# A change to a kernel

A Trainium2 kernel in Tile. Each change is traced through the code before it is run; then its result is given, and at the end why.

## The inputs

From the reference program:

~~~python
D_MODEL = 1024
BATCH = 1
SEQ = 1024
DEPTH = 1
DEC_BATCH = 1
DEC_SEQ = 32
PAST_LEN = 512
CHUNK = 64
HEAD_DIM = 64
ATT_WIDTH = D_MODEL // 2
N_HEADS = ATT_WIDTH // HEAD_DIM
N_KV_HEADS = N_HEADS // 2
GQA_GROUP = N_HEADS // N_KV_HEADS
ROT_DIM = HEAD_DIM // 4
ROPE_THETA = 500000.0
IDX_HEADS = 8
IDX_DIM = 64
TOPK_MAX = 256
RWKV_WIDTH = D_MODEL - ATT_WIDTH
RWKV_HEADS = RWKV_WIDTH // HEAD_DIM
W_LORA = 32
A_LORA = 32
G_LORA = 96
SHIFT_WIDTH = 3 * RWKV_WIDTH + W_LORA + A_LORA + G_LORA
PROJ_WIDTH = N_HEADS * HEAD_DIM + 2 * N_KV_HEADS * HEAD_DIM + IDX_HEADS * IDX_DIM + IDX_DIM + IDX_HEADS + SHIFT_WIDTH
D_FF = 4 * D_MODEL
NORM_EPS = 1e-6
GN_EPS = 64e-5
L2_EPS = 1e-12
kernel_name = 'hybrid_dsa_rwkv7_stream_step'
_drawn_inputs = setup_inputs
def setup_inputs(seed: int = 0) -> dict:
    key = jax.random.key(seed)
    ks = iter(jax.random.split(key, 40))
    def nrm(shape, scale):
        return jax.random.normal(next(ks), shape, jnp.float32) * scale
    L = DEPTH
    return {
        'x_prompt': nrm((BATCH, SEQ, D_MODEL), 1.0),
        'x_sample': nrm((DEC_BATCH, DEC_SEQ, D_MODEL), 1.0),
        'cache_k': nrm((L, DEC_BATCH, PAST_LEN, N_KV_HEADS, HEAD_DIM), 1.0),
        'cache_v': nrm((L, DEC_BATCH, PAST_LEN, N_KV_HEADS, HEAD_DIM), 1.0),
        'cache_kidx': nrm((L, DEC_BATCH, PAST_LEN, IDX_DIM), 1.0),
        'state_wkv': nrm((L, DEC_BATCH, RWKV_HEADS, HEAD_DIM, HEAD_DIM), 0.3),
        'state_shift': nrm((L, DEC_BATCH, 1, SHIFT_WIDTH), 1.0),
        'norm_mix': 1.0 + nrm((L, D_MODEL), 0.02),
        'w_in': nrm((L, D_MODEL, PROJ_WIDTH), D_MODEL ** -0.5),
        'q_gain': 1.0 + nrm((L, HEAD_DIM), 0.02),
        'k_gain': 1.0 + nrm((L, HEAD_DIM), 0.02),
        'kidx_ln_g': 1.0 + nrm((L, IDX_DIM), 0.02),
        'kidx_ln_b': nrm((L, IDX_DIM), 0.02),
        'mu_shift': jax.random.uniform(next(ks), (L, SHIFT_WIDTH), jnp.float32),
        'w0': nrm((L, RWKV_WIDTH), 0.5),
        'w2': nrm((L, W_LORA, RWKV_WIDTH), 0.5 * W_LORA ** -0.5),
        'a0': nrm((L, RWKV_WIDTH), 0.1),
        'a2': nrm((L, A_LORA, RWKV_WIDTH), 0.5 * A_LORA ** -0.5),
        'g2': nrm((L, G_LORA, RWKV_WIDTH), G_LORA ** -0.5),
        'k_k': 0.85 + nrm((L, RWKV_WIDTH), 0.05),
        'k_a': 1.0 + nrm((L, RWKV_WIDTH), 0.05),
        'r_k': nrm((L, RWKV_HEADS, HEAD_DIM), 0.1),
        'ln_x_g': 1.0 + nrm((L, RWKV_WIDTH), 0.02),
        'ln_x_b': nrm((L, RWKV_WIDTH), 0.02),
        'w_out': nrm((L, D_MODEL, D_MODEL), D_MODEL ** -0.5),
        'norm_ffn': 1.0 + nrm((L, D_MODEL), 0.02),
        'w_ff1': nrm((L, D_MODEL, D_FF), D_MODEL ** -0.5),
        'w_ff2': nrm((L, D_FF, D_MODEL), D_FF ** -0.5),
    }
def setup_inputs(seed=0):
    import zlib
    import numpy as np
    out = dict(_drawn_inputs(seed))
    spreads = {}
    factors = {'q_gain': 33.895,
     'kidx_ln_g': 2.737,
     'kidx_ln_b': 3.117,
     'k_k': 25.26,
     'ln_x_g': 7.378,
     'ln_x_b': 7.515,
     'norm_ffn': 3.21}
    for name, (base, spread) in spreads.items():
        noise = np.random.default_rng([zlib.crc32(name.encode()), seed]).standard_normal(out[name].shape)
        drawn = base * np.exp(spread * noise) if base else spread * noise
        out[name] = jnp.asarray(drawn.astype(out[name].dtype))
    for name, factor in factors.items():
        out[name] = (out[name] * factor).astype(out[name].dtype)
    return out
~~~

## The kernel

This version passes the check below. Parts that the changes do not touch are left out, as marked.

~~~python
import numpy as np
T=1056
OUTSHAPES={'y_prompt':(1024,1024),'y_sample':(32,1024),'k_prompt':(1024,256),'v_prompt':(1024,256),'kidx_prompt':(1024,64),
 'wkv_prompt':(8,64,64),'shift_prompt':(1696,),'k_sample':(32,256),'v_sample':(32,256),'kidx_sample':(32,64),'wkv_sample':(8,64,64),'shift_sample':(1696,)}
RAW=['w0','a0','x_prompt','x_sample','cache_k','cache_v','cache_kidx','state_wkv','w_in','w2','a2','g2','w_out','w_ff1','w_ff2']
def rope():
    inv=np.float32(500000.0)**(-np.arange(0,16,2,dtype=np.float32)/np.float32(16))
    pos=np.concatenate([np.arange(1024),512+np.arange(32),np.zeros(96)]).astype(np.float32)
    ang=(pos[:,None]*inv[None,:]).astype(np.float32)
    c=np.cos(ang.astype(np.float64)).astype(np.float32); s=np.sin(ang.astype(np.float64)).astype(np.float32)
    r=np.stack([np.concatenate([c,c],1),np.concatenate([-s,s],1)])
    return np.ascontiguousarray(r.reshape(2,9,128,16).transpose(0,2,1,3))
def gmask():
    s=np.arange(64)
    m=np.zeros((128,128),np.float32)
    m[:64,:64]=s[:,None]<s[None]; m[64:,:64]=m[:64,:64]
    m[:64,64:]=s[:,None]<=s[None]; m[64:,64:]=m[:64,64:]
    return m
def col(v,n=128):
    return np.ascontiguousarray(np.asarray(v).reshape(-1,128).T)
def padc(v):
    o=np.zeros((128,1),np.float32); o[:len(v),0]=v; return o
def shiftcols(v):
    return np.concatenate([padc(v[1536:1600]),padc(v[1600:1696])]+[padc(v[g*512+hp*128:g*512+hp*128+128]) for hp in range(4) for g in range(3)],1)
def pvec(I):
    f=lambda n:I[n][0]
    cols=[col(f('norm_mix')),col(f('norm_ffn')),
          shiftcols(f('mu_shift')),shiftcols(I['state_shift'][0,0,0]),
          col(f('w0')),col(f('a0')),col(f('k_k')),col(f('k_a')),col(f('r_k').reshape(-1)),col(f('ln_x_g')),col(f('ln_x_b'))]
    return np.ascontiguousarray(np.concatenate(cols,1).astype(np.float32))
def pack(I):
    A={n:np.ascontiguousarray(I[n]) for n in RAW}
# ... lines 33 to 39 left out
    A['eye16']=np.tile(np.eye(16,dtype=np.float32).reshape(1,256),(128,1))
# ... lines 41 to 52 left out
AF = mybir.ActivationFunctionType
ALU = mybir.AluOpType
AX = mybir.AxisListType
PSUM = bass.MemoryType.PSUM
DRAM = bass.MemoryType.DRAM
FMAX = 3.4028234663852886e38
BIG = 3.0e38
T = 1056
NT = 9
D = 1024
DEC = -0.5 * float(np.exp(-0.5))
TB = [(0, 352), (352, 352), (704, 352)]
ZB = [(1536, 64), (1600, 96)] + [(g * 512 + hp * 128, 128) for hp in range(4) for g in range(3)]
def rows_of(t):
    return 128 if t < 8 else 32
def keys_of(t):
    return 128 * (t + 1) if t < 8 else 544
class K:
    pass
def runs(o):
    r = []
    for a, n in o:
        if r and r[-1][0] + r[-1][1] == a:
            r[-1] = (r[-1][0], r[-1][1] + n)
        else:
            r.append((a, n))
    return r
def flat(a):
    return a.rearrange("p a b -> p (a b)")
def load_consts(S):
    nc, cp, I = S.nc, S.cp, S.I
    S.ident = cp.tile([128, 128], F32, name="ident")
    S.pv = cp.tile([128, I["pvec"].shape[1]], F32, name="pv")
    S.mhalf = cp.tile([128, 32], F32, name="mhalf")
    nc.gpsimd.memset(S.mhalf, -0.5)
    S.shl = cp.tile([128, 2, 14], F32, name="shl")
def shift_rows(S, rp, ps):
    nc, O = S.nc, S.O
    p = ps.tile([128, 512], F32, name="pr", bufs=PRB)
    nc.tensor.transpose(p[:28, :128], S.shl.rearrange("p a b -> p (a b)"), S.ident)
    so = S.rs.tile([28, 128], F32, name="tmp", bufs=2)
    nc.scalar.copy(so, p[:28, :128])
    for s, o in enumerate((O["shift_prompt"], O["shift_sample"])):
        nc.sync.dma_start(o[0:1536].rearrange("(a b) -> a b", a=12), so[s * 14:s * 14 + 12])
        nc.sync.dma_start(o[1536:1600].rearrange("(a b) -> a b", a=1), so[s * 14 + 12:s * 14 + 13, 0:64])
        nc.sync.dma_start(o[1600:1696].rearrange("(a b) -> a b", a=1), so[s * 14 + 13:s * 14 + 14, 0:96])
def rsqrt_small(S, out, in_, n):
    S.nc.gpsimd.tensor_tensor(out, in_, S.mhalf[:in_.shape[0], :n], op=ALU.pow)
def rms_rows(S, pool, x, xj, gbc, out, r):
    nc = S.nc
    ss = pool.tile([128, 3], F32, name="ss", bufs=2)[:r]
    nc.scalar.activation(xj, x, AF.Square, accum_out=ss[:, 0:1])
    nc.vector.tensor_scalar(ss[:, 1:2], ss[:, 0:1], 1.0 / D, 1e-6, op0=ALU.mult, op1=ALU.add)
    rsqrt_small(S, ss[:, 2:3], ss[:, 1:2], 1)
    nc.vector.scalar_tensor_tensor(out, x, ss[:, 2:3], gbc[:r], op0=ALU.mult, op1=ALU.mult)
def transpose_split(S, ps, tag, xs, hi, lo, t, r):
    nc = S.nc
    for q in range(2):
        pt = ps.tile([128, 4, 128], F32, name=tag, bufs=2)
        for b in range(4):
            f = (q * 4 + b) * 128
            nc.tensor.transpose(pt[:, b, :r], xs[:, f:f + 128], S.ident[:r, :r])
        dst = (slice(None), slice(q * 4, q * 4 + 4), slice(t * 128, t * 128 + r))
        nc.scalar.copy(hi[dst], pt[:, :, :r])
        nc.vector.tensor_tensor(lo[dst], pt[:, :, :r], hi[dst].bitcast(F32), op=ALU.subtract)
def phase_a(S, pwx, pwy, pa, pi, px, xp, ps, late):
    nc, I, O = S.nc, S.I, S.O
    w_in = I["w_in"][0]
    xh = xp.tile([128, 8, T], F32R, name="xh")
    xl = xp.tile([128, 8, T], F32R, name="xl")
    cs = pa.tile([128, NT, 16], F32, name="cs")
    sn = pa.tile([128, NT, 16], F32, name="sn")
    gains = pa.tile([128, 4, 64], F32, name="gains")
    def wprep(tag, o, n, dve=True):
        W = []
        pool, size = {"x": (pwx, 328), "y": (pwy, 512), "z": (late.get("pz"), 128)}[tag]
        for k in range(8):
            raw = pwx.tile([128, 512], F32, name="wraw", bufs=3)
            c = 0
            for a, m in runs(o if isinstance(o, list) else [(o, n)]):
                nc.sync.dma_start(raw[:, c:c + m], w_in[k * 128:(k + 1) * 128, a:a + m])
                c += m
            hi = pool.tile([128, size], F32R, name="wh" + tag, bufs=8)
            lo = pool.tile([128, size], F32R, name="wl" + tag, bufs=8)
            (nc.vector.tensor_copy if dve and k % HIM < HID else nc.scalar.copy)(hi[:, :n], raw[:, :n])
            nc.gpsimd.tensor_tensor(lo[:, :n], raw[:, :n], hi[:, :n].bitcast(F32), op=ALU.subtract)
            W.append((hi, lo))
        return W
    gbc = px.tile([128, D], F32, name="gbc")
    def x_load(t):
        r = rows_of(t)
        x = px.tile([128, D], F32, name="x", bufs=3)[:r]
        nc.sync.dma_start(x, I["x_prompt"][0][t * 128:t * 128 + r] if t < 8 else I["x_sample"][0])
        return x
    def x_tile(t, x):
        r = rows_of(t)
        rms_rows(S, px, x, junk2[:r], gbc, x, r)
        transpose_split(S, ps, "pt", x, xh, xl, t, r)
        if t == 8:
            for i, y in enumerate((xh, xl)):
                nc.gpsimd.tensor_copy(S.xs[:, :, 32 * i:32 * i + 32], y[:, :, 1024:T])
    def proj_tok(z, t, W, n):
        r = rows_of(t)
        acc = ps.tile([128, 512], F32, name="acc", bufs=ACB)
# ... lines 157 to 172 left out
    def rope(z, t, H):
        r = z.shape[0]
        t1 = pa.tile([128, 12, 16], F32, name="rt1", bufs=2)[:r, :H]
        t2 = pa.tile([128, 12, 16], F32, name="rt2", bufs=2)[:r, :H]
        c = cs[:r, t][:, None, :].to_broadcast([r, H, 16])
        s0 = sn[:r, t, 0:8][:, None, :].to_broadcast([r, H, 8])
        s1 = sn[:r, t, 8:16][:, None, :].to_broadcast([r, H, 8])
        nc.gpsimd.tensor_tensor(t1, z[:, :, 0:16], c, op=ALU.mult)
        nc.gpsimd.tensor_tensor(t2[:, :, 0:8], z[:, :, 8:16], s0, op=ALU.mult)
        nc.gpsimd.tensor_tensor(t2[:, :, 8:16], z[:, :, 0:8], s1, op=ALU.mult)
        nc.gpsimd.tensor_tensor(z[:, :, 0:16], t1, t2, op=ALU.add)
    iw = pa.tile([128, NT, 8], F32, name="iw")
    G = S.tk.tile([128, 4096], F32, name="G")
    S.sc, c = {}, 0
    for t in range(4, NT):
        n = 664 if t == 8 else 128 * (t + 1)
        S.sc[t] = G[:, c:c + n]
        c += n
    for t in (2, 3):
        S.sc[t] = S.tk.tile([128, 128 * (t + 1)], F32, name="AR", bufs=4)
    TK = []
    for SL in SLS:
        X = K()
        TK.append(X)
        X.SL, X.exact = SL, SL is SLS[0]
        for a, d in (("cnt", F32), ("nac", I32), ("cnd", I32), ("cns", F32), ("need", F32)):
            setattr(X, a, S.tk.tile([128, len(SL)], d, name=a + str(len(SL))))
        X.off = S.tk.tile([128, 2, len(SL)], F32, name="off" + str(len(SL)))
    ones = S.tk.tile([128, 1], F32, name="ones")
    nc.gpsimd.memset(ones, 1.0)
    junk, junk2 = [S.tk.tile([128, 1024], BF16, name="AR", bufs=4) for _ in range(2)]
    kiA = pi.tile([128, 1024], F32R, name="kiA")
    kiB = pi.tile([128, 1024], F32R, name="kiB")
    ksA = pi.tile([128, 544], F32R, name="ksA")
    ksB = pi.tile([128, 544], F32R, name="ksB")
    KN = {}
    def key_T(A, B, col, src, r):
        pt = ps.tile([128, 512], F32, name="pt", bufs=2)
        nc.tensor.transpose(pt[:, :r], flat(src), S.ident[:r, :r])
        nc.scalar.copy(A[:, col:col + r], pt[:, :r])
        nc.vector.tensor_tensor(B[:, col:col + r], pt[:, :r], A[:, col:col + r].bitcast(F32), op=ALU.subtract)
    def key_tile(t, W):
        r = rows_of(t)
        z = pa.tile([128, 328], F32, name="za", bufs=2)[:r]
# ... lines 217 to 219 left out
        st = pa.tile([128, 8], F32, name="st", bufs=2)[:r]
        nc.vector.tensor_reduce(st[:, 0:1], ik, AX.X, ALU.add)
        nc.vector.tensor_scalar(st[:, 1:2], st[:, 0:1], 1.0 / 64, None, op0=ALU.mult)
        xc = pa.tile([128, 64], F32, name="xc", bufs=2)[:r]
        nc.vector.tensor_scalar(xc, ik, st[:, 1:2], None, op0=ALU.subtract)
        jk = pa.tile([128, 64], F32, name="jk", bufs=2)[:r]
# ... lines 226 to 228 left out
        kn = pa.tile([128, 64], F32, name="kn", bufs=KNB)[:r]
# ... lines 230 to 235 left out
    def key_turn(t):
        r = rows_of(t)
        k2 = pa.tile([128, 2, 64], F32, name="ck", bufs=2)[:r]
        nc.gpsimd.tensor_copy(k2, KN.pop(t)[:, None, :].to_broadcast([r, 2, 64]))
        if t < 8:
            key_T(kiA, kiB, t * 128, k2, r)
        else:
            key_T(ksA, ksB, 512, k2, r)
    def cache_keys():
        for c in range(4):
            ck = pa.tile([128, 2, 64], F32, name="ck", bufs=2)
            for i in range(2):
                nc.sync.dma_start(ck[:, i], I["cache_kidx"][0, 0, c * 128:(c + 1) * 128])
            key_T(ksA, ksB, c * 128, ck, 128)
    def idx_tile(t, W):
        r = rows_of(t)
        z = pa.tile([128, 512], F32, name="zq", bufs=ZQB)[:r]
        proj_tok(z, t, W, 512)
        rope(z.rearrange("p (h d) -> p h d", h=8), t, 8)
        pt = ps.tile([128, 4, 128], F32, name="pt", bufs=2)
        for b in range(4):
            nc.tensor.transpose(pt[:, b, :r], z[:, b * 128:(b + 1) * 128], S.ident[:r, :r])
        qs = late["pj"].tile([128, 4, 2, 128], F32R, name="qs", bufs=2)
# ... lines 259 to 263 left out
        sc = S.sc[t]
        n = keys_of(t)
        A, B = (ksA, ksB) if t == 8 else (kiA, kiB)
        for h in range(8):
            w = iw[:r, t, h:h + 1]
            rl = late["pj"].tile([128, 1024], F32, name="rl", bufs=2)
            for c0 in range(0, n, 512):
                c1 = min(n, c0 + 512)
                pd = ps.tile([128, 512], F32, name="pd", bufs=6 - ACB)
                o = pd[:r, :c1 - c0]
                nc.tensor.matmul(o, qs[:, h // 2, h % 2, :r], A[:, c0:c1], start=True, stop=False)
                nc.tensor.matmul(o, qs[:, h // 2, h % 2, :r], B[:, c0:c1], start=False, stop=True)
                nc.scalar.activation(rl[:r, c0:c1], o, AF.Relu)
            if h == 0:
                nc.vector.tensor_scalar(sc[:r, :n], rl[:r, :n], w, None, op0=ALU.mult)
            else:
                nc.vector.scalar_tensor_tensor(sc[:r, :n], rl[:r, :n], w, sc[:r, :n], op0=ALU.mult, op1=ALU.add)
        if t < 8:
            nc.vector.memset(sc[0:64, n - 64:n], -1e38)
    def count(X, op, get, sc):
        for j, t in enumerate(X.SL):
            r = rows_of(t)
            n = S.sc[t].shape[1]
            nc.vector.tensor_scalar(junk[:r, :n], sc[t][:r, :n], get(j, r), None, op0=op, op1=ALU.add,
                                    accum_out=X.cnt[:r, j:j + 1])
    def topk(X):
        cnt, nac, cnd, need, cns = X.cnt, X.nac, X.cnd, X.need, X.cns
        cf = cnd.bitcast(F32)
        def c_of(j, r):
            return cf[:r, j:j + 1]
        count(X, ALU.is_ge, lambda j, r: 0.0, S.sc)
        nc.vector.tensor_scalar(nac, cnt, 256.0, -1.0, op0=ALU.is_lt, op1=ALU.mult)
        nc.vector.tensor_scalar(cnd, nac, 1 << 30, None, op0=ALU.bitwise_xor)
        yield
        for i in range(30, -1, -1):
            if X.exact:
                count(X, ALU.is_lt, c_of, S.sc)
            else:
                for j, t in enumerate(X.SL):
                    r = rows_of(t)
                    n = S.sc[t].shape[1]
                    nc.scalar.activation(junk2[:r, :n], S.sc[t][:r, :n], AF.Sign, bias=c_of(j, r), scale=-1.0,
                                         accum_out=cnt[:r, j:j + 1])
            nc.vector.tensor_tensor(nac, cnt, X.off[:, 0] if X.exact else X.off[:, 1], op=ALU.is_gt)
            nc.vector.scalar_tensor_tensor(cnd, nac, i, cnd, op0=ALU.logical_shift_left, op1=ALU.bitwise_xor)
            if i:
                nc.vector.tensor_scalar(cnd, cnd, 1 << (i - 1), None, op0=ALU.bitwise_xor)
            yield
        nc.vector.tensor_scalar(need, cf, 1.17549435e-38, None, op0=ALU.is_ge)
        nc.vector.scalar_tensor_tensor(need, cf, -1.17549435e-38, need, op0=ALU.is_le, op1=ALU.add)
        nc.vector.tensor_tensor(cf, cf, need, op=ALU.mult)
        if not X.exact:
            count(X, ALU.is_gt, c_of, S.sc)
            for j, t in enumerate(X.SL):
                r = rows_of(t)
                n = S.sc[t].shape[1]
                s = S.sc[t][:r, :n]
                e = S.eq[j % 2][:r, :n]
                nc.vector.tensor_scalar(e, s, c_of(j, r), BIG, op0=ALU.is_le, op1=ALU.mult)
                nc.vector.tensor_tensor_reduce(out=e, in0=e, in1=s, op0=ALU.add, op1=ALU.min, scale=1.0, scalar=FMAX,
                                               accum_out=cns[:r, j:j + 1])
                yield
            nc.vector.tensor_scalar(need, cnt, 256.0, None, op0=ALU.is_ge)
            nc.vector.tensor_tensor(cns, cns, cf, op=ALU.subtract)
            nc.vector.tensor_tensor(cns, cns, need, op=ALU.mult)
            nc.vector.tensor_tensor(cf, cns, cf, op=ALU.add)
        nc.vector.tensor_scalar(cns, cf, -1.0, None, op0=ALU.mult)
        for j, t in enumerate(X.SL):
            r = rows_of(t)
            g = S.sc[t][:r]
# ... lines 334 to 345 left out
    def norm_tile(t, W, H, gain, dst):
        r = rows_of(t)
        n = H * 64
        z = pa.tile([128, 512], F32, name="zq", bufs=ZQB)[:r, :n]
        proj_tok(z, t, W, n)
        qk = z.rearrange("p (h d) -> p h d", h=H)
        sq = pa.tile([128, 8, 64], F32, name="sq", bufs=1)[:r, :H]
        nc.scalar.square(sq, qk)
        st = pa.tile([128, 2, 8], F32, name="stq", bufs=2)[:r, :, :H]
# ... lines 355 to 361 left out
    def zs_block(i, W, o_, pool, mu1):
        zc, m = ZB[i]
        zm = pool.tile([128, T], F32, name="zm", bufs=ZMB)[:m]
        tm = pool.tile([128, T], F32, name="tm", bufs=ZMB)[:m]
        mu = S.pv[:m, 16 + i:17 + i]
        nc.gpsimd.memset(tm[:, 0:1], 0.0)
        for b, (o, n) in enumerate(TB):
            acc = ps.tile([128, 512], F32, name="acc", bufs=ACB)
# ... lines 370 to 378 left out
            with S.tc.high_priority(EVP) if i in EVI else nullcontext():
                if b == 2:
                    nc.scalar.copy(S.shl[:m, :, zc // 128 + (zc == 1600)], acc[:m, 319:352:32])
                if b in ZMD:
                    nc.vector.tensor_scalar(zm[:, o:o + n], acc[:m, :n], mu1[:m, i:i + 1], None, op0=ALU.mult)
# ... lines 384 to 388 left out
        nc.sync.dma_start(S.zsd[zc:zc + m], zm)
    tk = [topk(X) for X in TK]
    def main():
        pend = [x_load(0)]
        nc.sync.dma_start(gbc, I["norms"][0:1].partition_broadcast(128))
        nc.sync.dma_start(S.ident, I["ident"])
        pend.append(x_load(1))
        nc.vector.memset(S.sc[8][:, 544:664], FMAX)
        for X in TK:
            nc.gpsimd.memset(X.cnt, 0.0)
            nc.gpsimd.memset(X.cns, 0.0)
            for j, t in enumerate(X.SL):
                n = S.sc[t].shape[1]
                for i in range(2):
                    nc.gpsimd.memset(X.off[:, i, j:j + 1], float(n - 256 - 256 * i))
# ... lines 404 to 433 left out
    def step(n):
        for i, g in enumerate(tk):
            m = min(n, left[i])
            left[i] -= m
            for _ in range(m):
                next(g)
    mu1 = pwx.tile([128, 14], F32, name="mu1")
    def main2():
        nc.gpsimd.memset(S.shl, 0.0)
        nc.gpsimd.tensor_scalar(mu1, S.pv[:, 16:30], -1.0, 1.0, op0=ALU.mult, op1=ALU.add)
        W = late["W"]
# ... lines 445 to 449 left out
        for t in range(NT):
            norm_tile(t, Wn, 8, 0, S.qd[t * 128:t * 128 + rows_of(t)])
            if t == 8:
                S.mb[7] = S.mp.tile([128, 1024], BF16, name="mb7")
            step(STEP)
    gs = [("x", [0]), ("y", [2, 5, 8, 11]), ("x", [3, 6]), ("y", [9, 12]), ("x", [4, 7]), ("z", [10]), ("x", [13, 1])]
    def cols(j):
        o = [(1608 + ZB[i][0], ZB[i][1]) for i in gs[j][1]]
        return o, sum(n for _, n in o)
    def main3(pool, j0, j1):
        for j in range(j0, j1):
            W = late["W"]
# ... lines 462 to 476 left out
    def masks():
        for g in tk:
            for _ in g:
                pass
    return main, main2, main3, masks
PAR = (slice(0, 64), slice(64, 128))
def rwkv_setup(S):
    nc, I = S.nc, S.I
    S.gm = S.rs.tile([128, 128], F32, name="gm")
    nc.sync.dma_start(S.gm, I["gmask"])
    S.bones = S.rs.tile([128, 2], F32, name="bones")
    nc.sync.dma_start(S.bones, I["bones"])
    bone2 = S.rs.tile([128, 128], F32, name="tmp", bufs=2)
    nc.sync.dma_start(bone2, I["bone2"])
    S.cen = S.rs.tile([128, 128], F32, name="cen")
    nc.vector.scalar_tensor_tensor(S.cen, bone2, -1.0 / 64, S.ident, op0=ALU.mult, op1=ALU.add)
    S.lm = S.rs.tile([128, 34], F32, name="lm")
    nc.sync.dma_start(S.lm, I["lanes"])
    S.ones = S.rs.tile([128, 64], F32, name="ones")
    nc.gpsimd.memset(S.ones, 1.0)
    S.hv = S.rs.tile([128, 4, 4], F32, name="hv")
# ... lines 498 to 500 left out
    S.g2 = S.rs.tile([96, 512], F32, name="g2")
    nc.sync.dma_start(S.g2, I["g2"][0])
    w = S.rs.tile([32, 2, 512], F32, name="tmp", bufs=2)
    nc.sync.dma_start(w[:, 0], I["w2"][0])
    nc.sync.dma_start(w[:, 1], I["a2"][0])
    S.w3 = S.rs.tile([96, 2, 512], F32R, name="w3")
# ... lines 507 to 509 left out
def eng(S, name, u):
    return S.nc.gpsimd if name in (POOLU0 if u == 0 else POOLU) else S.nc.vector
def rwkv_front(S, u, U, B):
# ... lines 513 to 515 left out
    U.n, U.NC, U.w, U.t0, U.u = n, NC, w, t0, u
    U.done = U.tokens = 0
    wr = S.rs.tile([32, 2, 256], F32, name="tmp", bufs=2)[:, :, :n]
    nc.sync.dma_start(wr[:, 0], S.zsd[1536:1568, t0:t0 + n])
    nc.sync.dma_start(wr[:, 1], S.zsd[1568:1600, t0:t0 + n])
    k_ = S.rs.tile([128, 4, 256], F32, name="k", bufs=1)
    def load(g, z):
        nc.sync.dma_start(z[:, :, :n], S.zsd[g * 512:g * 512 + 512, t0:t0 + n].rearrange("(h p) t -> p h t", p=128))
    load(1, k_)
    nc.scalar.activation(wr[:, 0], wr[:, 0], AF.Tanh)
    wa = S.rs.tile([96, 2, 256], F32R, name="wa", bufs=1)[:, :, :n]
# ... lines 527 to 530 left out
    def tmp():
        return S.rs.tile([128, 4, 256], F32, name="tmp", bufs=2)[:, :, :n]
    def lora(i, out):
        for g in range(2):
            p = S.ps.tile([128, 2, 256], F32, name=S.pr[0], bufs=S.pr[1])
            for h in range(2):
                hp = 2 * g + h
                nc.tensor.matmul(p[:, h, :n], S.w3[:, i, hp * 128:hp * 128 + 128], wa[:, i], start=True, stop=True)
            for h in range(2):
                hp = 2 * g + h
                nc.scalar.activation(out[:, hp], p[:, h, :n], AF.Tanh, scale=0.5, bias=S.hv[:, 2 + i, hp:hp + 1])
    sq = tmp()
    for hp in range(4):
# ... lines 544 to 549 left out
    tha = S.rf.tile([128, 4, 256], F32, name="tha", bufs=1)[:, :, :n]
    lora(1, tha)
    yield
    D1 = S.rf.tile([128, 4, 4, 65], F32, name="D1", bufs=1)[:, :, :NC, :w + 1]
    nc.gpsimd.memset(D1[:, :, :, 0], 0.0)
    for hp in range(4):
# ... lines 556 to 559 left out
    U.stage = 1
    r_ = S.rs.tile([128, 4, 256], F32, name="r", bufs=1)
    load(0, r_)
    r = r_[:, :, :n]
    kk = S.rf.tile([128, 4, 256], F32, name="kk", bufs=1)[:, :, :n]
# ... lines 565 to 568 left out
    Ep = S.rf.tile([128, 4, 4, 65], F32, name="Ep", bufs=1)[:, :, :NC, :w + 1]
# ... lines 570 to 572 left out
    U.PC = S.rs.tile([128, 4, 4], F32, name="PC", bufs=3)
    nc.gpsimd.tensor_copy(U.PC[:, :NC].rearrange("p c h -> p h c"), Ep[:, :, :, w])
    f = tmp()
    for hp in range(4):
# ... lines 577 to 583 left out
    KB = S.P[U.i % 2].tile([128, 4, 4, 2, 64], F32, name="KB", bufs=1)
    U.KB = KB
    if w < 64:
        nc.gpsimd.memset(KB[:, 0, :, :, w:64], 0.0)
    def chunked(dst, a, E, e):
        e.tensor_tensor(dst, a, E, op=ALU.mult)
    def by_chunk(a):
        return a.rearrange("p h (c t) -> p h c t", t=w)
    for par in range(2):
# ... lines 593 to 596 left out
    for hp in range(4):
        nc.vector.scalar_tensor_tensor(rk[:, hp], r[:, hp], S.pv[:, 60 + hp:61 + hp], k[:, hp], op0=ALU.mult, op1=ALU.mult)
    U.bst = head_stat(S, S.ps, rk, n, "bst")
    U.stage = 2
    yield
    U.AR = []
    U.G = S.G[U.i % 2]
    for c in range(NC):
        while B and B.done <= c:
            yield
        AR = S.P[U.i % 2].tile([128, 4, 2, 64], F32, name="AR", bufs=4)
# ... lines 608 to 612 left out
        p = [S.ps.tile([128, 4, 128], F32, name=S.pr[0], bufs=S.pr[1]) for _ in range(2)]
        for hp in range(4):
            for par in range(2):
                nc.tensor.matmul(p[par][:, hp], KB[PAR[par], c, hp].rearrange("p a b -> p (a b)"),
                                 AR[PAR[par], hp].rearrange("p a b -> p (a b)"), start=True, stop=True)
        for par in range(2):
            nc.vector.tensor_tensor(U.G[:, par, c], p[par], S.gm[:, None, :].to_broadcast([128, 4, 128]), op=ALU.mult)
# ... lines 620 to 622 left out
    U.finish = lane_inverse(S, U, nc.vector if u in DINV else nc.gpsimd)
    S.fronts += 1
    yield
def rwkv_prelude(S, rp, U):
    nc = S.nc
    n, t0 = U.n, U.t0
    U.v = v = rp.tile([128, 4, 256], F32, name="v", bufs=2)[:, :, :n]
    nc.sync.dma_start(v, S.zsd[1024:1536, t0:t0 + n].rearrange("(h p) t -> p h t", p=128))
    U.zg = zg = rp.tile([96, 256], F32, name="zg", bufs=2)
    nc.sync.dma_start(zg[:, :n], S.zsd[1600:1696, t0:t0 + n])
    nc.scalar.activation(zg[:, :n], zg[:, :n], AF.Tanh, scale=0.5)
    nc.vector.tensor_scalar(zg[:, :n], zg[:, :n], 0.5, 0.5, op0=ALU.mult, op1=ALU.add)
def rwkv_tokens(S, rp, ps, U, c):
    nc, w = S.nc, U.w
    KBs = rp.tile([128, 2, 4, 64], F32, name="KBs", bufs=TOKB)
    VU = rp.tile([128, 2, 4, 64], F32, name="VU", bufs=TOKB)
    if w < 64:
        nc.gpsimd.memset(VU, 0.0)
    for par in range(2):
        p = ps.tile([128, 4, 64], F32, name=TOKP[0], bufs=TOKP[1])
        for hp in range(4):
            nc.tensor.transpose(p[:, hp], U.KB[PAR[par], c, hp].rearrange("p a b -> p (a b)"), S.ident[PAR[par], PAR[par]])
        nc.scalar.copy(KBs[:, par], p)
    p = ps.tile([64, 4, 2, 64], F32, name=TOKP[0], bufs=TOKP[1])
    for hp in range(4):
        nc.tensor.transpose(p[:w, hp].rearrange("p a b -> p (a b)"), U.v[:, hp, c * w:c * w + w], S.ident)
    for par in range(2):
        nc.scalar.copy(VU[par * 64:par * 64 + w, par], p[:w, :, par])
    U.tokens = c + 1
    return KBs, VU
def rwkv_join(S, ps, U):
    nc = S.nc
    X1 = U.X1.rearrange("p (c h) t -> p c h t", c=4)
    def pc():
        return ps.tile([128, 512], F32, name="pr", bufs=PRB).rearrange("p (a b c) -> p a b c", a=4, b=4)
    p = pc()
    for cc in range(4):
        for hp in range(4):
            for par, b in ((0, 64), (1, 0)):
                nc.tensor.matmul(p[b + 32:b + 64, cc, hp], U.G[b:b + 32, par, cc, hp, 32:64], X1[b:b + 32, cc, hp],
                                 start=True, stop=True)
    for par, b in ((0, 64), (1, 0)):
        nc.scalar.copy(X1[b + 32:b + 64], p[b + 32:b + 64])
    p = pc()
    for cc in range(4):
        for hp in range(4):
# ... lines 669 to 671 left out
    for par, b in ((0, 64), (1, 0)):
        nc.scalar.copy(U.G[b:b + 32, par, :, :, 32:64], p[b:b + 32])
def head_stat(S, ps, sq, n, name="rn"):
    nc = S.nc
    nt = (n + 127) // 128
    r = min(n, 128)
    p = ps.tile([128, 2, 4, 2], F32, name=S.pr[0], bufs=S.pr[1])
    for t in range(nt):
        for hp in range(4):
            nc.tensor.matmul(p[:r, t, hp], sq[:, hp, t * 128:t * 128 + r], S.bones, start=True, stop=True)
    rn = S.rs.tile([128, 16], F32, name=name, bufs=3)[:r, :nt * 8]
    nc.vector.tensor_copy(rn, p[:r, :nt].rearrange("p a b c -> p (a b c)"))
    return rn
def head_bcast(S, ps, rn, n):
    nc = S.nc
    r, nt = rn.shape[0], rn.shape[1] // 8
    x = S.rs.tile([128, 2, 4, 128], F32, name="tmp", bufs=2)[:r, :nt]
    nc.scalar.copy(x.rearrange("p a b (c d) -> p (a b c) d", c=2), rn[:, :, None].to_broadcast([r, nt * 8, 64]))
    for g in range(2):
        p = ps.tile([128, 2, 256], F32, name=S.pr[0], bufs=S.pr[1])
        for h in range(2):
            for t in range(nt):
                nc.tensor.transpose(p[:, h, t * 128:t * 128 + r], x[:, t, 2 * g + h], S.ident[:r, :r])
        yield g, p[:, :, :n]
def lane_inverse(S, U, eng):
    nc = S.nc
    t0 = S.rf2.tile([128, 1024], F32, name="L", bufs=1)
    t1 = S.rf2.tile([128, 1024], F32, name="Yl", bufs=1)
    tm = S.rf2.tile([128, 64], F32, name="tl", bufs=1)
    G = U.G
    def v(t, o, m, w):
        return t[:, o:o + m * w].rearrange("p (a b) -> p a b", a=m)
# ... lines 704 to 707 left out
    def part(par, p, b):
        return G[p:p + 32, par, :, :, 32 * b:32 * b + 32].rearrange("p c h t -> p (c h) t")
# ... lines 710 to 724 left out
    def finish():
        def pj():
            return S.ps.tile([128, 16, 32], F32, name=S.pr[0], bufs=S.pr[1])
# ... lines 728 to 742 left out
        if U.w == 64:
            U.X1 = S.P[0].tile([128, 16, 32], F32, name="X1", bufs=1)
# ... lines 745 to 748 left out
def rwkv_back(S, rp, ps, U, state):
    nc, I, O = S.nc, S.I, S.O
    n, NC, w, u = U.n, U.NC, U.w, U.u
    G, AR = U.G, U.AR
    y = rp.tile([128, 4, 4, 64], F32, name="y", bufs=YB)
    def pc():
        return ps.tile([128, 512], F32, name="pc", bufs=1)
    def quarter(p):
        return p[:, 0:256].rearrange("p (a b) -> p a b", a=4)
# ... lines 758 to 762 left out
    if u == 4:
        st = rp.tile([128, 4, 64], F32, name="st", bufs=3)
        si = S.rs.tile([64, 8, 64], F32, name="tmp", bufs=2)
        nc.sync.dma_start(si, I["state_wkv"][0, 0].rearrange("h v k -> v h k"))
        p = quarter(pc())
        for hp in range(4):
            nc.tensor.transpose(p[:, hp], si[:, 2 * hp:2 * hp + 2].rearrange("p a b -> p (a b)"), S.ident[0:64, 0:64])
        nc.scalar.copy(st, p)
    for c in range(NC):
        KBs, VU = tok[c]
# ... lines 773 to 775 left out
        for hp, par in pairs:
            a, b = PAR[par], PAR[1 - par]
            nc.tensor.matmul(pR[b, hp], G[a, par, c, hp, 0:64], VU[a, par, hp], start=(hp == 0), stop=(first and hp == 3))
        if not first:
            for hp, par in pairs:
                a, b = PAR[par], PAR[1 - par]
                nc.tensor.matmul(pR[b, hp], AR[c][a, hp, 0], st[a, hp], start=False, stop=(hp == 3))
        rh = rp.tile([128, 4, 64], F32, name="rh", bufs=2)
# ... lines 784 to 786 left out
        for hp in range(4):
            for par in range(2):
                b = PAR[1 - par]
                nc.tensor.matmul(pU[b, hp], G[b, par, c, hp, 0:64], rh[b, hp], start=True, stop=True)
        nc.vector.tensor_copy(VU[64:128, 0], pU[64:128])
        nc.scalar.copy(VU[0:64, 1], pU[0:64])
        yield
        pS = quarter(pc())
        for hp in range(4):
            for par in range(2):
                nc.tensor.matmul(pS[PAR[par], hp], KBs[:, par, hp], VU[:, par, hp], start=True, stop=True)
        sn = rp.tile([128, 4, 64], F32, name="st", bufs=3)
        pcb = U.PC[:, c][:, :, None].to_broadcast([128, 4, 64])
        if first:
            nc.vector.tensor_tensor(sn, pS, pcb, op=ALU.mult)
        else:
            nc.vector.tensor_tensor(sn, pS, st, op=ALU.add)
            nc.vector.tensor_tensor(sn, sn, pcb, op=ALU.mult)
        yield
        pY = quarter(ps.tile([128, 512], F32, name="pr", bufs=PRB))
        for hp, par in pairs:
            nc.tensor.matmul(pY[PAR[par], hp], VU[:, par, hp], G[:, par, c, hp, 64:128], start=(hp == 0), stop=(first and hp == 3))
        if not first:
            for hp, par in pairs:
                a = PAR[par]
                nc.tensor.matmul(pY[a, hp], st[a, hp], AR[c][a, hp, 1], start=False, stop=(hp == 3))
        nc.scalar.copy(y[:, :, c], pY)
        st = sn
        U.done = c + 1
# ... lines 816 to 819 left out
        if c + 2 < NC:
            tok.append(rwkv_tokens(S, rp, ps, U, c + 2))
        elif U.next and TOKN and len(U.next.tok) < U.next.NC:
            U.next.tok.append(rwkv_tokens(S, rp, ps, U.next, len(U.next.tok)))
        yield
    U.done = 4
    state["st"] = st
    if u >= 3:
        p = pc()[0:64].rearrange("p (a b c) -> p a b c", a=2, b=4)
        p2 = ps.tile([128, 512], F32, name="pr", bufs=PRB)[0:64].rearrange("p (a b c) -> p a b c", a=2, b=4)
        for hp in range(4):
            nc.tensor.transpose(p[:, 0, hp], st[0:64, hp], S.ident[0:64, 0:64])
        for hp in range(4):
            nc.tensor.transpose(p2[:, 1, hp], st[64:128, hp], S.ident[64:128, 64:128])
        so = S.rs.tile([64, 4, 2, 64], F32, name="tmp", bufs=2)
# ... lines 835 to 840 left out
    U.y = y
    yield
def rwkv_norm(S, rp, ps, U):
# ... lines 844 to 848 left out
    sq = S.rs.tile([128, 4, 256], F32, name="tmp", bufs=2)[:, :, :n]
    for g in range(2):
        p = ps.tile([128, 2, 256], F32, name="pr", bufs=PRB)[:, :, :n]
# ... lines 852 to 866 left out
    for g in range(2):
        p = ps.tile([128, 2, 256], F32, name="pr", bufs=PRB)[:, :, :n]
# ... lines 869 to 874 left out
YB = 2
JOFF = 1000
def rwkv_all(S, order):
    state = {"st": None}
    S.units = units = [K() for _ in order]
    fronts = []
    for i, U in enumerate(units):
        U.i, U.stage, U.tok = i, 0, []
        U.next = units[i + 1] if i + 1 < len(units) else None
        fronts.append(rwkv_front(S, order[i], U, units[i - 2] if i > 1 else None))
    def ahead(i):
        for _ in fronts[i]:
            if units[i].stage == 2 and i + 1 < len(order) and PRE and i >= PREI:
                break
            yield
        else:
            return
        yield
        for _ in range(PRE):
            next(fronts[i + 1])
            yield
        yield from fronts[i]
    def norm(i):
        if i >= 0:
            yield from rwkv_norm(S, S.P[0], S.ps, units[i])
        if 0 <= i + 2 < len(order):
            rwkv_prelude(S, S.P[0], units[i + 2])
    def first():
        U = units[0]
# ... lines 904 to 910 left out
        U.begun = True
# ... lines 912 to 915 left out
    for i in range(-2, len(order) + 1):
        gens = []
        B = front = None
        if i > 0:
            back = rwkv_back(S, S.P[0], S.ps, units[i], state) if i < len(order) else None
        if i >= -1:
            gens.append(norm(i - 1))
            if back:
                B = units[max(i, 0)]
# ... lines 925 to 935 left out
def attn_load(S, j, samp):
# ... lines 937 to 939 left out
    for which in "kv":
        if samp:
            x = S.at.tile([128, 5, 64], F32, name=which + "s", bufs=1)
            nc.sync.dma_start(x[:, 0:4], I["cache_" + which][0, 0, :, j].rearrange("(t p) d -> p t d", p=128))
            nc.sync.dma_start(x[0:32, 4], O[which + "_sample"][:, cs])
        else:
            x = S.rs.tile([128, 8, 64], F32, name=which + "p", bufs=1)
# ... lines 947 to 949 left out
def attn_all(S, ap, ps):
    nc, I, O = S.nc, S.I, S.O
    items = [(j, t) for j in range(4) for t in ORD]
    J, W = {}, {}
    def prep(j, samp):
        nt, n, sx = (5, 544, "s") if samp else (8, 1024, "p")
        kt, vt = S.kv.pop((j, samp), None) or attn_load(S, j, samp)
        A, B = [ap.tile([128, 1024], F32R, name=x, bufs=1)[:, :n] for x in ("K", "Kl")]
        for t0 in range(0, nt, 4):
            t1 = min(nt, t0 + 4)
            p = ps.tile([128, 512], F32, name="ptr", bufs=PTB)
            r = 32 if t0 == 4 and samp else 128
            k2 = ap.tile([128, 4, 2, 64], F32, name="k2", bufs=1)
# ... lines 963 to 970 left out
    def query(k):
# ... lines 972 to 977 left out
        w.m = ap.tile([128, 8], F32, name="m", bufs=3)[:r]
        q = ap.tile([128, 128], F32, name="q", bufs=2)[:r]
        nc.sync.dma_start(q, S.qd[t * 128:t * 128 + r, j * 128:j * 128 + 128])
        p = ps.tile([128, 512], F32, name="ptr", bufs=PTB)[0:64, 0:256]
        for h in range(2):
            nc.tensor.transpose(p[:, h * 128:h * 128 + r], q[:, h * 64:h * 64 + 64], S.ident[:r, :r])
        w.Q = X = ap.tile([128, 2, 128], F32R, name="Q", bufs=2)
# ... lines 985 to 987 left out
    def scores(k, h):
        j, t = items[k]
        w = W[k]
        r, n, X = w.r, w.n, w.Q
        A, _, B = J[j, t == 8]
        w.s[h] = s = ap.tile([128, 1024], F32, name="s", bufs=XPB)[:r, :n]
        m = w.m[:, h * 3:h * 3 + 2]
        for i, c0 in enumerate(range(0, n, 512)):
            c1 = min(n, c0 + 512)
            pd = ps.tile([128, 512], F32, name="pd", bufs=PDB)[:r, :c1 - c0]
# ... lines 998 to 1003 left out
    def inverse_sums(k):
        w = W[k]
        nc.vector.reciprocal(w.m[:, 6:8], w.m[:, 6:8])
        w.x = ap.tile([128, 2, 64], F32, name="x", bufs=2)[:w.r]
        nc.gpsimd.tensor_copy(w.x, w.m[:, 6:8][:, :, None].to_broadcast([w.r, 2, 64]))
    def turn(k, g):
# ... lines 1010 to 1012 left out
        p = ps.tile([128, 2, 2, 128], F32, name="ptr", bufs=PTB)
        hi = ap.tile([128, 2, 2, 128], F32, name="ph", bufs=PH)
# ... lines 1015 to 1021 left out
    def product(k, g, nk, x, hi):
# ... lines 1023 to 1025 left out
        if g == 0:
            w.pb = ps.tile([128, 512], F32, name="po", bufs=1)
            w.po = w.pb[:, 0:r]
        po = w.po
        V = J[j, t == 8][1]
# ... lines 1031 to 1038 left out
        t1 = ap.tile([128, 128], F32, name="t1", bufs=2)[:, :r]
# ... lines 1040 to 1043 left out
    def begin(k):
        j, t = items[k]
        if t == 8 or t == 0:
            prep(j, t == 8)
        query(k)
        yield
        for h in range(2):
            scores(k, h)
            yield
        inverse_sums(k)
        yield
    N = len(items)
# ... lines 1056 to 1073 left out
def split_w(S, raw, hi, lo, i):
    nc = S.nc
    nc.scalar.copy(hi, raw)
    (nc.vector if i % 2 else nc.gpsimd).tensor_tensor(lo, raw, hi.bitcast(F32), op=ALU.subtract)
WORD = (6, 7, 0, 1, 2, 3, 4, 5)
SLOT = ("k", "r", "w3", "tha", "kk", "L", "Yl", "D1", "Ep")
def slot(S, i, dt):
    return (S.rs if i < 3 else S.rf2 if SLOT[i] in ("L", "Yl") else S.rf).tile([128, D], dt, name=SLOT[i], bufs=1)
def load_w_out(S):
    S.wraw = {}
    for i, k in enumerate(WORD):
        S.wraw[k] = raw = slot(S, i, F32)
        S.nc.sync.dma_start(raw, S.I["w_out"][0, k * 128:k * 128 + 128])
def split_w_out(S):
    S.wout = {}
    g = S.P[1].tile([128, 4, D], F32R, name="G")
    b = S.P[1].tile([128, 2, D], F32R, name="KB")
    for i, k in enumerate(WORD):
# ... lines 1092 to 1094 left out
        else:
            hi = [S.P[1].tile([128, 512], F32R, name="AR", bufs=4) for _ in range(2)]
# ... lines 1097 to 1102 left out
        S.wout[k] = hi, lo
def project(S, t, x, o, of, tag):
    nc, I, ps = S.nc, S.I, S.ps
# ... lines 1106 to 1119 left out
    for g in range(2):
        acc = ps.tile([128, 512], F32, name=tag, bufs=2)
# ... lines 1122 to 1138 left out
def project_early(S, rp, tiles):
    o2 = rp.tile([128, 2, 2, 8, 128], F32R, name="G")
    x2 = rp.tile([128, 2, D], F32, name="KB", bufs=1)
    for i, t in enumerate(tiles):
        project(S, t, x2[:, i % 2], o2[:, i % 2], lambda: rp.tile([128, 4, 128], F32, name="AR", bufs=4), "pr")
        yield
def phase_c(S, pools, ps):
    nc, tc, I, O = S.nc, S.tc, S.I, S.O
    with tc.tile_pool(name="hn", bufs=1) as hp_, tc.tile_pool(name="w1", bufs=1) as w1p:
        def load_w1(p, n, f, i):
            raw = p.tile([128, 8, 128], F32, name="w1r", bufs=n)
            nc.sync.dma_start(raw, I["w_ff1"][0, :, f:f + 128].rearrange("(k p) f -> p k f", p=128))
            hi = p.tile([128, 8, 128], F32R, name="w1h", bufs=n)
            lo = p.tile([128, 8, 128], F32R, name="w1l", bufs=n)
            split_w(S, raw, hi, lo, i)
            return hi, lo
        hh = hp_.tile([128, 8, T], F32R, name="hh")
        hl = hp_.tile([128, 8, T], F32R, name="hl")
        with tc.tile_pool(name="wg", bufs=1) as wg, tc.tile_pool(name="wp", bufs=1) as wp:
            gbc = wg.tile([128, D], F32, name="gbc")
            of = lambda: wp.tile([128, 4, 128], F32, name="of", bufs=2)
            for t in CORD:
                r = rows_of(t)
                o = None if t in EARLYT else wp.tile([128, 2, 8, 128], F32R, name="o2", bufs=2)
                x = wp.tile([128, D], F32, name="xr", bufs=2)[:r]
# ... lines 1164 to 1169 left out
                xj = S.rs.tile([128, D], F32, name="tmp", bufs=2)[:r]
# ... lines 1171 to 1175 left out
        with tc.tile_pool(name="ff", bufs=1) as fp:
            ya = fp.tile([128, 8, T], F32, name="ya")
            NE = 8
            for e in range(NE):
                H2 = []
                for b in range(4):
                    f0 = (e * 4 + b) * 128
                    w1h, w1l = W1.pop() if W1 else load_w1(fp, 2, f0, b)
                    h2h = fp.tile([128, T], F32R, name="h2h", bufs=5)
                    h2l = fp.tile([128, T], F32R, name="h2l", bufs=5)
                    H2.append((h2h, h2l))
                    for o, n in TB:
                        acc = ps.tile([128, 512], F32, name="pd", bufs=PDB)[:, :n]
# ... lines 1189 to 1193 left out
                        rl = fp.tile([128, 352], F32, name="rl", bufs=3)[:, :n]
# ... lines 1195 to 1198 left out
                for m_ in range(8):
                    c = slice(m_ * 128, m_ * 128 + 128)
                    raw = fp.tile([128, 4, 128], F32, name="w2r", bufs=2)
                    nc.sync.dma_start(raw, I["w_ff2"][0, e * 512:e * 512 + 512, c].rearrange("(k p) f -> p k f", p=128))
                    w2h = fp.tile([128, 4, 128], F32R, name="w2h", bufs=3)
                    w2l = fp.tile([128, 4, 128], F32R, name="w2l", bufs=3)
                    split_w(S, raw, w2h, w2l, m_)
                    for o, n in TB:
                        acc = ps.tile([128, 512], F32, name=("pr", "po", "pr", "pc")[o // 352 + m_ & 3], bufs=2 if o // 352 + m_ & 1 == 0 else 1)[:, :n]
# ... lines 1208 to 1218 left out
                    if e == NE - 1:
                        for t0, nt in ((0, 4), (4, 4), (8, 1)):
                            r = rows_of(t0)
                            h = fp.tile([r, nt, 128], F32, name="hres%d" % r, bufs=HRB)
                            nc.scalar.dma_start(h, S.hd[t0 * 128:t0 * 128 + nt * r, c].rearrange("(t p) f -> p t f", p=r))
                            pt = ps.tile([128, 4, 128], F32, name="ptr", bufs=PTB)[:r, :nt]
# ... lines 1225 to 1229 left out
STEP = 1
PREI = 0
F0 = 200
F1 = 0
HRB = 4
EVP = 300
EVI = (13, 1)
PRP = 0
EARLYT = (0, 1, 2)
CORD = (3, 0, 4, 1, 5, 2, 8, 7, 6)
TOKP = ("pr", 2)
TOKN = 1
PRB = 2
PDB = 2
PTB = 2
PRE = 2
EARLYF = 3
MA = 8
ATT0 = 0
BOFF = 300
TOKB = 3
FOFF = 0
EARLY = 0
POOLU0 = ('k','tha','KB0')
POOLU = ('tha',)
RORD = (0, 1, 2, 3, 4)
RAT = 1
XPB = 3
DINV = ()
ORD = [8,0,1,2,3,4,5,7,6]
ZQB = 3
ACB = 2
HIM = 2
HID = 0
ZMD = ()
PHM = 2
PHD = (1,)
ZMB = 2
EI = 5
SLS = ((2,3,4,8),(5,6,7))
IDXO = (2,3,4,5,8,6,7)
PH = 4
AHEAD = 6
LAG = 3
WBT = 3
CKT = 6
LAGT = 3
KNB = 5
OFF = 0
def body(tc, I, O, dbg=None):
    nc = tc.nc
    S = K()
    S.nc, S.tc, S.I, S.O, S.dbg = nc, tc, I, O, dbg or {}
    pool = lambda **kw: tc.tile_pool(bufs=1, **kw)
    with pool(name="const") as cp, pool(name="dram", space=DRAM) as dp:
        S.cp, S.dp = cp, dp
        load_consts(S)
        S.qd = dp.tile([T, 512], F32, name="qd")
        S.zsd = dp.tile([1696, T], F32, name="zsd")
        S.od = dp.tile([1024, T], F32, name="od")
        S.hd = dp.tile([T, 1024], F32, name="hd")
        def opened(name, side="left"):
            p = pool(name=name, side=side)
            return p, p.__enter__()
        def close(*ps):
            for p in ps:
                p.__exit__(None, None, None)
        mask, S.mp = opened("mask")
        mp = S.mp
        S.mb = {t: mp.tile([rows_of(t), keys_of(t)], BF16, name=f"mb{t}") for t in range(NT) if t != 7}
        S.xs = mp.tile([128, 8, 64], F32R, name="mb7")
        p1a, S.tk = opened("p1a", "right")
        with pool(name="xnt") as xp, pool(name="psA", space=PSUM) as ps:
# ... lines 1303 to 1316 left out
            eq = te.tile([128, 2, 1024], F32, name="KB")
# ... lines 1318 to 1340 left out
        rb, rp = opened("rb")
        at, S.at = opened("at")
        rf2, S.rf2 = opened("rf2", "right")
        psb = pool(name="psB", space=PSUM)
        S.ps = ps = psb.__enter__()
        S.pr = ("pr", PRB)
        class P1:
            def tile(self, shape, dt, name, bufs=1):
                return (te if name == "KB" else S.tk).tile(shape, dt, name=name, bufs=bufs)
        S.P = [rp, P1()]
        S.G = [rp.tile([128, 2, 4, 4, 128], F32, name="G")]
# ... lines 1352 to 1360 left out
        S.G.append(S.tk.tile([128, 2, 4, 4, 128], F32, name="G"))
# ... lines 1362 to 1380 left out
SHAPES = [(1, 1024, 1024), (1, 32, 1024), (1, 1, 1024, 4, 64), (1, 1, 1024, 4, 64), (1, 1, 1024, 64),
          (1, 1, 8, 64, 64), (1, 1, 1, 1696), (1, 1, 32, 4, 64), (1, 1, 32, 4, 64), (1, 1, 32, 64),
          (1, 1, 8, 64, 64), (1, 1, 1, 1696)]
def kernel(**inputs):
# ... lines 1385 to 1389 left out
    for n, a in ins.items():
        arrays[f"in_{n}_dram"] = a
        I[n] = nc.dram_tensor(f"in_{n}_dram", a.shape, mybir.dt.from_np(a.dtype), kind="ExternalInput").ap()
    for i, (n, s) in enumerate(OUTSHAPES.items()):
        O[n] = nc.dram_tensor(f"out_{i}_dram", s, F32, kind="ExternalOutput").ap()
# ... lines 1395 to 1399 left out
~~~

## The check

Each version is built for the chip and then run in the instruction-level simulator with its race detector on. The run must end, and the outputs must be finite and agree with the reference within bounds. A version can fail by a data race, a semaphore race, a deadlock, NaN or inf, wrong values, a read of memory that it has not written, or a refusal by the build. The simulator fills memory that was never written with NaN and refuses most reads of bytes that still belong to an earlier tile. Tile gives a tile its slot at its first write; tiles of one tag take their slots in the order in which the code first writes them, while other ready work may be reordered; a deadlock over slots is found when the kernel is built.

## Change 1, to the kernel above

~~~diff
--- before.py
+++ after.py
@@ -197,7 +197,7 @@
         X.SL, X.exact = SL, SL is SLS[0]
         for a, d in (("cnt", F32), ("nac", I32), ("cnd", I32), ("cns", F32), ("need", F32)):
             setattr(X, a, S.tk.tile([128, len(SL)], d, name=a + str(len(SL))))
-        X.off = S.tk.tile([128, 2, len(SL)], F32, name="off" + str(len(SL)))
+        X.off = S.tk.tile([128, len(SL)], F32, name="off" + str(len(SL)))
     ones = S.tk.tile([128, 1], F32, name="ones")
     nc.gpsimd.memset(ones, 1.0)
     junk, junk2 = [S.tk.tile([128, 1024], BF16, name="AR", bufs=4) for _ in range(2)]
@@ -297,14 +297,18 @@
         yield
         for i in range(30, -1, -1):
             if X.exact:
-                count(X, ALU.is_lt, c_of, S.sc)
+                count(X, ALU.is_ge, c_of, S.sc)
+                nc.vector.tensor_scalar(nac, cnt, 255.5, float(1 << i), op0=ALU.is_lt, op1=ALU.mult)
+                nc.vector.scalar_tensor_tensor(cnd, nac, (1 << i) >> 1, cnd, op0=ALU.bitwise_xor, op1=ALU.bitwise_xor)
+                yield
+                continue
             else:
                 for j, t in enumerate(X.SL):
                     r = rows_of(t)
                     n = S.sc[t].shape[1]
                     nc.scalar.activation(junk2[:r, :n], S.sc[t][:r, :n], AF.Sign, bias=c_of(j, r), scale=-1.0,
                                          accum_out=cnt[:r, j:j + 1])
-            nc.vector.tensor_tensor(nac, cnt, X.off[:, 0] if X.exact else X.off[:, 1], op=ALU.is_gt)
+            nc.vector.tensor_tensor(nac, cnt, X.off, op=ALU.is_gt)
             nc.vector.scalar_tensor_tensor(cnd, nac, i, cnd, op0=ALU.logical_shift_left, op1=ALU.bitwise_xor)
             if i:
                 nc.vector.tensor_scalar(cnd, cnd, 1 << (i - 1), None, op0=ALU.bitwise_xor)
@@ -395,12 +399,11 @@
         pend.append(x_load(1))
         nc.vector.memset(S.sc[8][:, 544:664], FMAX)
         for X in TK:
-            nc.gpsimd.memset(X.cnt, 0.0)
+            nc.gpsimd.memset(X.cnt, 255.75 if X.exact else 0.0)
             nc.gpsimd.memset(X.cns, 0.0)
             for j, t in enumerate(X.SL):
                 n = S.sc[t].shape[1]
-                for i in range(2):
-                    nc.gpsimd.memset(X.off[:, i, j:j + 1], float(n - 256 - 256 * i))
+                nc.gpsimd.memset(X.off[:, j:j + 1], float(n - 512))
         Wa = wprep("x", [(1536, 72), (768, 256)], 328, False)
         nc.sync.dma_start(cs, I["rope"][0])
         nc.sync.dma_start(sn, I["rope"][1])
@@ -634,15 +637,14 @@
     nc.vector.tensor_scalar(zg[:, :n], zg[:, :n], 0.5, 0.5, op0=ALU.mult, op1=ALU.add)
 def rwkv_tokens(S, rp, ps, U, c):
     nc, w = S.nc, U.w
-    KBs = rp.tile([128, 2, 4, 64], F32, name="KBs", bufs=TOKB)
+    KBs = rp.tile([128, 4, 2, 64], F32, name="KBs", bufs=TOKB)
     VU = rp.tile([128, 2, 4, 64], F32, name="VU", bufs=TOKB)
     if w < 64:
         nc.gpsimd.memset(VU, 0.0)
-    for par in range(2):
-        p = ps.tile([128, 4, 64], F32, name=TOKP[0], bufs=TOKP[1])
-        for hp in range(4):
-            nc.tensor.transpose(p[:, hp], U.KB[PAR[par], c, hp].rearrange("p a b -> p (a b)"), S.ident[PAR[par], PAR[par]])
-        nc.scalar.copy(KBs[:, par], p)
+    p = ps.tile([128, 4, 2, 64], F32, name=TOKP[0], bufs=TOKP[1])
+    for hp in range(4):
+        nc.tensor.transpose(p[:, hp].rearrange("p a b -> p (a b)"), U.KB[:, c, hp].rearrange("p a b -> p (a b)"), S.ident)
+    nc.scalar.copy(KBs, p)
     p = ps.tile([64, 4, 2, 64], F32, name=TOKP[0], bufs=TOKP[1])
     for hp in range(4):
         nc.tensor.transpose(p[:w, hp].rearrange("p a b -> p (a b)"), U.v[:, hp, c * w:c * w + w], S.ident)
@@ -794,7 +796,7 @@
         pS = quarter(pc())
         for hp in range(4):
             for par in range(2):
-                nc.tensor.matmul(pS[PAR[par], hp], KBs[:, par, hp], VU[:, par, hp], start=True, stop=True)
+                nc.tensor.matmul(pS[PAR[par], hp], KBs[:, hp, par], VU[:, par, hp], start=True, stop=True)
         sn = rp.tile([128, 4, 64], F32, name="st", bufs=3)
         pcb = U.PC[:, c][:, :, None].to_broadcast([128, 4, 64])
         if first:
~~~

### Trace

1. Hunks in order.
   - `X.off` shrinks from `[128, 2, len(SL)]` to `[128, len(SL)]`, in tags `off4` and `off3`.
   - In `topk`, the exact branch counts with `is_ge` and forms `nac` as `(cnt < 255.5) * 2^i`. One two-xor instruction updates `cnd`, then it yields and continues. The other branch reads `X.off` whole.
   - In `main`, `X.cnt` is preset to 255.75 for the exact group and 0.0 for the other. `off` is filled with `n - 512`.
   - In `rwkv_tokens`, `KBs` becomes `[128, 4, 2, 64]`. One PSUM tile of tag `pr` replaces two, and four full transposes replace eight half ones.
   - In `rwkv_back`, `KBs[:, par, hp]` becomes `KBs[:, hp, par]`.

2. `off` first. Does the inexact group get its old numbers? The old index 1 held `n - 256 - 256 * 1`, which is `n - 512`. The new memset writes `float(n - 512)` into `X.off[:, j:j+1]` for each t in (5,6,7), covering all three columns and 128 rows. `nac`, `cnt` and `off` are all `[128, 3]`. For n = 768, 896 and 1024 the values are 256, 384 and 512, as before. The exact group's `off4` is written and never read in the printed lines. The tiles shrink by a few bytes.

3. Is the new rejection test the old one? The old test was `cnt_lt > n - 256`. Without NaN, `cnt_ge = n - cnt_lt`, so it means `cnt_ge < 256`, and for integer counts `< 255.5` is the same.
   - For t = 8, n = 664, with 120 columns of `FMAX` from `nc.vector.memset(S.sc[8][:, 544:664], FMAX)`. The old limit was `cnt_lt > 408`; the new one is `cnt_ge < 256` with the pads counted. These agree, since 664 - 408 = 256.
   - The sums stay below 1025, exact in fp32.

4. Could a candidate be NaN, where the complement breaks?
   - Positive path: `cnd` starts at 0x40000000. An all-ones exponent is tried only after 0x7F000000 (1.7e38) is accepted, which needs 256 entries that large. Only t = 8 has such entries, the 120 pads, and 120 < 256, so it is rejected.
   - Negative path: the start is 0xBFFFFFFF and each trial clears one bit. Even if bits 30 to 24 are all rejected, the trial at i = 23 is 0xFF7FFFFF, which is -FLT_MAX. Scores and the -1e38 mask are all at least that, so it is accepted. No NaN is compared.

5. Bit update by hand.
   - i = 30, rejected, positive start: `nac` = 1073741824, exact in fp32 and below 2^31 for int32. `nac ^ (1 << 29) ^ 0x40000000` = 0x20000000. The old code gave 0x40000000 ^ 0x40000000, then ^ 0x20000000: equal.
   - i = 30, accepted: 0x60000000 both ways.
   - i = 12: the immediate is `(1 << 12) >> 1` = 2048, the old `1 << 11`.
   - i = 0: the immediate is 0 and only the rejected bit flips, as with `if i:` false.
   - The loop still yields once per trip, 31 times, so `left` budgets are unchanged.

6. Are the operands legal? The Trainium skill's page on DVE scalar operands and raw-bit mode says xor is exact on the 32-bit lane and an immediate is a raw 32-bit pattern there. The printed kernel already passes `1 << 30` to a xor `tensor_scalar`, and an int immediate to `scalar_tensor_tensor`. All new immediates are 0 or powers of two, so they would survive an fp32 carriage too. `nac`, formed by compare-then-mult into I32, has the form of the first `nac` line. Both tensor inputs of the xor start at partition 0, so no quadrants differ. The same-engine chain cnt, nac, cnd goes through tiles that Tile tracks.

7. What of rows 32 to 127 in the t = 8 column, which `count` never writes because `r` = 32? With 0.0 preset, `0 < 255.5` would reject every bit and `cnd` would reach NaN patterns. The preset is 255.75. In the first test `cnt < 256.0` it is true, giving -1 and 0xBFFFFFFF. In the loop `255.75 < 255.5` is false, so every trial is accepted and `cnd` ends at 0x80000000, which is -0.0. The old preset 0.0 also gave -1, then `0 > 408` false, hence the same end. The later `need` and `cf` lines over all 128 rows see finite values. The preset's only other printed reader is the inexact block, which the exact group skips. Lines 334 to 345 of `topk` and 404 to 433 of `main` are left out.

8. Transposes. `U.KB[:, c, hp]` is `[128, 2, 64]`, flattened to `[128, 128]`. With the full `S.ident` the output is `[128, 128]`, where row = (a, b) and column = channel partition. `p[:, hp]` flattened as (2, 64) puts channels 0-63 in par 0 and 64-127 in par 1. So `p[:, hp, par]` equals the old `p_par[:, hp]`, whatever slot order each half used inside KB, because every channel keeps its own row order. hp = 0, par = 0 and hp = 3, par = 1 (columns 448 to 511) both fit.

9. Does the contraction over 128 partitions meet unwritten bytes? The old code transposed both halves of the same `c, hp`, so the same bytes are read. For w < 64, `nc.gpsimd.memset(KB[:, 0, :, :, w:64], 0.0)` fills the tail on all partitions. The product writes in 593-596 are left out, but the set read is unchanged. KB entries pass with identity zeros for the other channels.

10. PSUM. The tile holds 4·2·64 = 512 fp32 = 2048 bytes, one bank exactly, the limit given by the PSUM page of the Trainium skill. Tag `pr` already serves `[128, 512]` tiles. Each transpose writes 128 disjoint columns and nothing accumulates, so clearing bits bank-wide costs nothing. The scalar copy reads the same tile, so Tile orders it after all four transposes.

11. Slots: per call there are now two `pr` tiles instead of three, each released after its own scalar copies. Neither is held while the other is requested, except by work already issued, so the two-buffer ring loses pressure. The removed copy took only its own wait. `KBs` keeps 2048 bytes per partition and `TOKB` = 3.

12. Consumer: `KBs[:, hp, par]` is `[128, 64]` with unit step, against `VU[:, par, hp]` `[128, 64]`, into `pS[PAR[par], hp]`. This matches step 8. `VU` keeps its layout. No other printed line indexes `KBs`; lines 773-775 and 816-819 of `rwkv_back` are left out.

13. Weighing: no fault was found. The riskiest new access is the exact group's reading of unwritten rows of `cnt` under the reversed test, closed by the 255.75 preset. Next is the reordered `KBs`, closed by the matching index in the `pS` matmul. The forecast is that the version should pass, with remaining doubt in the unprinted lines and the immediate's encoding.

Verdict before the run: it passes the check (chance of passing: 90 in 100).

### Result

The version passed the check. It also gave the right result on a Trainium2 chip.

## Why change 1 passed

A near version produced NaN or inf:

~~~text
NonfiniteError: cnd4_117 has 96 nan elements, 18.75%
~~~

From that version to this one:

~~~diff
--- before.py
+++ after.py
@@ -299,5 +299,5 @@
             if X.exact:
                 count(X, ALU.is_ge, c_of, S.sc)
-                nc.vector.tensor_scalar(nac, cnt, 256.0, float(1 << i), op0=ALU.is_lt, op1=ALU.mult)
+                nc.vector.tensor_scalar(nac, cnt, 255.5, float(1 << i), op0=ALU.is_lt, op1=ALU.mult)
                 nc.vector.scalar_tensor_tensor(cnd, nac, (1 << i) >> 1, cnd, op0=ALU.bitwise_xor, op1=ALU.bitwise_xor)
                 yield
@@ -400,5 +400,5 @@
         nc.vector.memset(S.sc[8][:, 544:664], FMAX)
         for X in TK:
-            nc.gpsimd.memset(X.cnt, 0.0)
+            nc.gpsimd.memset(X.cnt, 255.75 if X.exact else 0.0)
             nc.gpsimd.memset(X.cns, 0.0)
             for j, t in enumerate(X.SL):
~~~

The place most easily broken is the t = 8 column of `X.cnt`. `count` writes only `junk[:r, :n]` and `accum_out=X.cnt[:r, j:j + 1]` with r = 32, so 96 rows keep the preset, while the threshold lines work on all 128 rows. With 255.75, `255.75 < 255.5` is false and every trial is accepted: 0xBFFFFFFF goes down to 0x80000000, which is -0.0.

In the near version the preset is 0.0 and the test is `256.0, float(1 << i), op0=ALU.is_lt`. `0 < 256` rejects every bit. At i = 23 the trial 0xFF7FFFFF is rejected and 0xFFBFFFFF is written, a NaN. The message fits: `cnd4` has 128 × 4 = 512 elements, and 96 are 18.75%, the rows of one column. That it is the t = 8 column follows from `rows_of`.

Both lines are needed, because 255.75 is also below 256.0. The kernel before the change kept 0.0 safely, because its test was `is_gt` against 664 - 256 = 408, and 0 fails it.

The rule comes from the code: a test turned round also turns round what the preset means. `KBs[:, hp, par]` matches the new layout, and four transposes of 128 columns fill 2048 bytes, exactly one PSUM bank.

The trace in hindsight. The forecast was right. Step 7 decided it: it named the 96 unwritten rows, computed that a 0.0 preset would drive `cnd` to NaN, and closed this with 255.75; the near run shows that NaN.

No step that the verdict rests on is found false. Step 6's "All new immediates are 0 or powers of two" holds for the xor immediates and the multiplier but overlooks 255.5, which is neither, though fp32 holds it exactly.

Recounted: 31 trips, 0x20000000 after a rejection at i = 30, `off` values 256, 384 and 512, two `pr` tiles per call instead of three. Step 13's doubt over the immediate's encoding is settled by the passing run, and on the chip by its right result. Steps 7, 9 and 12 noted left-out lines and guessed nothing about them.

To carry over. When a count test is turned from "too many below" to "too few at or above", check which rows the counting never writes and what their preset gives under the new test, through every trip of the bit search.
